# A change to a kernel

A Trainium2 kernel in raw Bass. Each change is traced through the code before it is run; then its result is given, and at the end why.

## The inputs

From the reference program:

~~~python
D_MODEL = 1024
BATCH = 1
SEQ = 128
DEPTH = 2
DEC_BATCH = 1
DEC_SEQ = 512
PAST_LEN = 128
GRID_W = 64
CHUNK = 128
EPS = 1e-6
GMLP_GROUPS = 4
GMLP_W = 256
CONV_W = 256
CONV_K = 31
RET_HEADS = 4
RET_DK = 64
RET_DV = 64
RET_W = RET_HEADS * RET_DV
MLA_HEADS = 4
MLA_Q_LORA = 192
MLA_KV_LORA = 128
MLA_NOPE = 64
MLA_ROPE = 32
MLA_V = 64
MLA_W = MLA_HEADS * MLA_V
MIX_W = GMLP_W + CONV_W + RET_W + MLA_W
ROPE_THETA = 10000.0
N_EXPERTS = 16
EXPERT_FF = 1024
EC_CAPACITY = 2
IN_SIZES = (GMLP_W, GMLP_W, CONV_W, CONV_W, RET_HEADS * RET_DK, RET_HEADS * RET_DK, RET_W, RET_W, RET_W, MLA_Q_LORA, MLA_KV_LORA, MLA_ROPE)
IN_W = sum(IN_SIZES)
F32 = jnp.float32
kernel_name = 'hybrid_prefix_diffusion_trunk'
~~~

The reference program's inputs, by name, type and shape:

~~~text
x_prompt: float32 [1, 128, 1024]
x_sample: float32 [1, 512, 1024]
cache_mla_ckv: float32 [1, 2, 128, 128]
cache_mla_kpe: float32 [1, 2, 128, 32]
state_ret: float32 [1, 2, 2, 4, 64, 64]
c: float32 [1, 1024]
c_ctx: float32 [1024]
w_mod: float32 [2, 1024, 6144]
b_mod: float32 [2, 6144]
norm1_g: float32 [2, 1024]
w_in: float32 [2, 1024, 2656]
sg_norm_g: float32 [2, 256]
sg_w: float32 [2, 4, 128, 128]
sg_b: float32 [2, 4, 128]
conv_w: float32 [2, 31, 256]
conv_b: float32 [2, 256]
conv_ln_g: float32 [2, 256]
conv_ln_b: float32 [2, 256]
conv_pw: float32 [2, 256, 256]
ret_decay_f: float32 [2, 4]
ret_decay_b: float32 [2, 4]
ret_gn_g: float32 [2, 256]
q_norm_g: float32 [2, 192]
w_uq: float32 [2, 192, 384]
kv_norm_g: float32 [2, 128]
w_ukv: float32 [2, 128, 512]
w_out: float32 [2, 1024, 1024]
norm2_g: float32 [2, 1024]
router: float32 [2, 1024, 16]
w_gate: float32 [2, 16, 1024, 1024]
w_up: float32 [2, 16, 1024, 1024]
w_down: float32 [2, 16, 1024, 1024]
final_norm_g: float32 [1024]
~~~

## The kernel

This version passes the check below. Parts that the changes do not touch are left out, as marked.

~~~python
from contextlib import ExitStack
import concourse.bass as bass
from concourse import mybir
import numpy as np
F32 = mybir.dt.float32
ALU = mybir.AluOpType
ACT = mybir.ActivationFunctionType
AX = mybir.AxisListType
P = 128
D = 1024
KD = D // P
DEPTH = 2
TS, TP = 4, 1
NT = TS + TP
CTX = TS
NTOK = NT * P
NKEY = NTOK + P
SAMPLE, PROMPT = TS * P, TP * P
HEADS = 4
GW = 256
# ... lines 21 to 24 left out
CVAL = CROW - 2 * PAD
CPROMPT = SAMPLE + 2 * PAD
QL, KL, ROPE, NOPE, QK = 192, 128, 32, 64, 96
MLA_IN = QL + KL + ROPE
EXPERTS, FF = 16, 1024
KF = FF // P
CAPS, CAPP = 64, 16
PAIRS = EXPERTS // 2
HALFW = 512
QW = 256
STRIP = 32
# ... lines 36 to 121 left out
    if _k == "att_end":
        N_JOBS += [f"pv.{len(BLOCKS) - 1}"]
        T_JOBS += ["yd.0", "yd.1", "yd.p"]
for _jobs in (W_JOBS, T_JOBS, N_JOBS):
    if len(_jobs) % 2:
        _jobs.append("spare")
# ... lines 128 to 134 stand in the diff
LAST_JOB.update({("out", i): f"o.{i}.p" for i in range(4)})
LAST_JOB.update({("mod", i): f"mod.{i}" for i in range(24)})
PARAMS = dict(n1g=KD, n2g=KD, bmod=48, router=KD * STRIP, sgg=NG, convb=NG, lng=NG, lnb=NG, gng=NG, dec=12,
              convw=NG * TAPS, sgb=NG * P, sgw=HEADS * P, pw=NG * GW, qg=QL, kvg=KL, wuq=2 * HEADS * QK,
              wukv=HEADS * 2 * NOPE, cache=KL + ROPE, s0=2 * NG * NOPE)
CONSTS = dict(ident=P, mean=P, expo=2 * P, mask=2 * P, qpos=2 * P, kpos=2, cos=TS * ROPE,
              sin=TS * ROPE, iota=CAPS, eps=1, strips=2)
def spans(sizes):
    out, at = {}, 0
# ... lines 144 to 151 left out
START = 1
class Jobs:
    def __init__(self, jobs, moe, per_expert, done, out, ahead=0):
        self.at = {j: i for i, j in enumerate(jobs)}
        self.dense, self.layer, self.expert, self.done_sem, self.out_sem = len(jobs), len(jobs) + moe, per_expert, done, out
        self.ahead = ahead
        assert len(self.at) == len(jobs) and self.layer % 2 == 0 and per_expert % 2 == 0 and ahead % 2 == 0
# ... lines 159 to 162 left out
    def full(self, l, job, e=0):
        return l * self.layer + e * self.expert + self.index(job) + self.ahead
    def half(self, l, job, e=0):
        return l * (self.layer // 2) + e * (self.expert // 2) + self.index(job) // 2 + self.ahead // 2
    def claim(self, pe, l, job, e=0):
        pe.wait_ge(self.out_sem[self.buf(job)], START + self.half(l, job, e))
    def finish(self, ins):
        ins.then_inc(self.done_sem, 1)
    def wait(self, eng, l, job, e=0):
        eng.wait_ge(self.done_sem, START + self.full(l, job, e) + 1)
    def take(self, ins, job):
        ins.then_inc(self.out_sem[self.buf(job)], 1)
    def taken(self, eng, l, job, e=0):
        eng.wait_ge(self.out_sem[self.buf(job)], START + self.half(l, job, e) + 1)
    def layers_taken(self, eng, l):
        for s in self.out_sem:
            eng.wait_ge(s, START + l * (self.layer // 2) + self.ahead // 2)
    def layers_done(self, eng, l):
        eng.wait_ge(self.done_sem, START + l * self.layer + self.ahead)
    def start(self, eng):
        for s in (self.done_sem, *self.out_sem):
            eng.sem_inc(s, START)
class Chain:
    def __init__(self, eng, sem, per_layer):
        self.eng, self.sem, self.per_layer = eng, sem, per_layer
        self.base, self.n = 0, 0
    def start_layer(self, l, before=0):
        self.base, self.n = l * self.per_layer + before, 0
    def mark(self, ins):
        ins.then_inc(self.sem, 1)
        self.n += 1
        return self.n
    def wait(self, n):
        self.eng.wait_ge(self.sem, self.base + n)
# ... lines 197 to 202 left out
def build(nc, io):
    ctx = ExitStack()
    with ctx:
        def sb(name, n):
            return ctx.enter_context(nc.sbuf_tensor(name, [P, n], F32))[:, :]
        def sem(name):
            return ctx.enter_context(nc.semaphore(name))
# ... lines 210 to 216 left out
        xn = carve(xn_r, 0, NT, D)
        yT = carve(xn_r, 0, KD, NTOK)
        h_r = sb("ht", KD * NTOK)
# ... lines 220 to 229 left out
        def con(name, *dims, parts=(0, P)):
            return carve(con_r, CAT[name][0], *(dims or (CONSTS[name],)), parts=parts)
        ident, mean_w = con("ident"), con("mean")
# ... lines 233 to 247 left out
        ss, std, rstd = small(NT), small(NT), small(NT)
# ... lines 249 to 252 left out
        ss_unit = lgt[:, 0:2, :].rearrange("p a b -> p (a b)")[:, 0:NT * 4].rearrange("p (t u) -> p t u", t=NT)
# ... lines 254 to 323 left out
        hm, hmp = moe(h_r, HALFW), moe(par_r, QW)
        hmT, hmpT = moe(h_r, HALFW // P, P), moe(h_r, QW // P, P)
        Sp = moe(h_r, 2, CAPP)
        Spw = moe(h_r, 4, 2, CAPP)
        Gp = moe(h_r, P)
        S = moe(par_r, TS, 2, CAPS)
        Sw = moe(par_r, TS, 2, CAPS)
        G = moe(par_r, 2, TS * P)
        xeT = moe(par_r, KD, 2, CAPS)
        work = carve(h_r, D + QW + 2 * NT * EXPERTS, NTOK, parts=(0, EXPERTS))
        cum = carve(par_r, KEPT + QW + 2 * TS * 2 * CAPS, NTOK, parts=(0, EXPERTS))
        psW = ctx.enter_context(nc.psum_tensor("wide", [P, 2, 1024], F32))[:, :, :]
        psT = ctx.enter_context(nc.psum_tensor("turned", [P, 2, 512], F32))[:, :, :]
        psN = ctx.enter_context(nc.psum_tensor("narrow", [P, 2, 512], F32))[:, :, :]
        W = Jobs(W_JOBS, 0, 0, sem("wide_done"), [sem("wide_out0"), sem("wide_out1")])
        T = Jobs(T_JOBS, T_MOE, T_PAIR, sem("turned_done"), [sem("turned_out0"), sem("turned_out1")])
        N = Jobs(N_JOBS, 0, 0, sem("narrow_done"), [sem("narrow_out0"), sem("narrow_out1")], 2 * MOD_FIRST)
        assert N_JOBS[-1] == f"modc.{MOD_FIRST - 1}"
        s_consts, s_x, s_cond = sem("consts_landed"), sem("x_landed"), sem("cond_landed")
        s_params = sem("params_landed")
        s_unit = [sem(f"unit_landed{i}") for i in range(NSTREAM)]
        s_slot = [sem(f"slot_landed{i}") for i in range(RING)]
        s_gu_used, s_dn_used = sem("gateup_used"), sem("down_used")
        s_cond_ready, s_passed = sem("cond_ready"), sem("waits_passed")
        s_dve = sem("vector_step")
        s_mixed = sem("spatial_out")
        s_unit_sq, s_ss, s_rstd, s_xn_act = sem("unit_squares"), sem("squares_added"), sem("rstd_ready"), sem("xn_by_scalar")
        s_sq, s_std, s_xn, s_scale = sem("squares_ready"), sem("std_ready"), sem("xn_ready"), sem("scale_ready")
        s_mss, s_mstd, s_lat, s_qrot = sem("latent_squares"), sem("latent_std"), sem("latents_ready"), sem("queries_rotated")
        s_ctx_out = sem("ctx_stored")
        s_pads, s_sig, s_conv, s_csq = sem("pads_ready"), sem("conv_gate"), sem("conv_ready"), sem("conv_squares")
        s_cstd, s_crs, s_zin, s_z = sem("conv_std"), sem("conv_rstd"), sem("conv_normed"), sem("conv_silu")
        s_vss, s_vstd, s_vn = sem("spatial_squares"), sem("spatial_std"), sem("spatial_normed")
        s_nmax = sem("score_max")
        s_dec, s_dexp, s_dlog, s_lg = sem("decay_in"), sem("decay_exp"), sem("decay_log"), sem("log_decay")
        s_tab, s_msk = sem("decay_tables"), sem("masks_ready")
        s_kdk, s_qtd, s_sret = sem("k_decayed"), sem("q_decayed"), sem("states_ready")
        s_ocen, s_osq, s_ovar, s_ostd, s_yc = sem("ret_centred"), sem("ret_squares"), sem("ret_var"), sem("ret_std"), sem("ret_out")
        s_res, s_st_out = sem("residual_added"), sem("state_stored")
# ... lines 363 to 368 stand in the diff
        def bank(R, job, rows=P):
            return {id(W): psW, id(T): psT, id(N): psN}[id(R)][0:rows, R.buf(job), :]
        mod_h = io["w_mod"].rearrange("l (k p) n -> l p k n", p=P)
        in_h = io["w_in"].rearrange("l (k p) n -> l p k n", p=P)
        out_h = io["w_out"].rearrange("l (k p) n -> l p k n", p=P)
        down_h = io["w_down"].rearrange("l e (k p) n -> l e p k n", p=P)
# ... lines 375 to 380 left out
        def _(sp):
            for R, _jobs in RINGS:
                R.start(sp)
            for s in (s_silu, s_hm):
                sp.sem_inc(s, START)
            sp.dma_start(sT.rearrange("p k s -> p (k s)"), io["cond"]).then_inc(s_cond, 16)
            sp.dma_start(con_r, io["consts"]).then_inc(s_consts, 16)
            sp.dma_start(x[:, 0:TS, :], io["x_sample"][0].rearrange("(t p) d -> p t d", p=P)).then_inc(s_x, 16)
            sp.dma_start(x[:, CTX, :], io["x_prompt"][0]).then_inc(s_x, 16)
            sp.wait_ge(s_consts, 16)
            def load_unit(l, n):
# ... lines 392 to 405 left out
                src = {"mod": mod_h, "in": in_h, "out": out_h}[kind][bass.ds(at, 1), :, :, lo:lo + w]
                sp.dma_start(stream[:, n % NSTREAM, :, 0:w], src.rearrange("l p k n -> (l p) k n")).then_inc(s_unit[n % NSTREAM], 16)
            def load_gateup(l, e, k):
                for i, w in enumerate(("w_gate", "w_up")):
                    src = io[w][bass.ds(l, 1), bass.ds(e, 1), k * P:(k + 1) * P, :]
                    sp.dma_start(ring[:, k, i, :], src.rearrange("l e p n -> (l e p) n")).then_inc(s_slot[k], 16)
            def load_down(l, e, j):
                src = down_h[bass.ds(l, 1), bass.ds(e, 1), :, 2 * j:2 * j + 2, :]
                sp.dma_start(ring[:, KD + j, :, :], src.rearrange("l e p k n -> (l e p) k n")).then_inc(s_slot[KD + j], 16)
# ... lines 415 to 442 left out
            sp.dma_start(stream_r[:, 0:D], io["final_g"].partition_broadcast(P)).then_inc(s_fg, 16)
            sp.wait_ge(s_y, NT)
            sp.dma_start(io["y_sample"][0].rearrange("(t p) d -> p t d", p=P), xn[:, 0:TS, :]).then_inc(s_ystored, 16)
            sp.dma_start(io["y_prompt"][0], xn[:, CTX, :]).then_inc(s_ystored, 16)
            sp.wait_ge(s_ystored, 32)
        @block.tensor
        def _(pe):
# ... lines 450 to 482 left out
            def norm(l, which):
                for k in range(KD):
                    job = f"{which}.{k}"
                    if k == 0:
                        pe.wait_ge(s_xn_act, (2 * l + (which == "norm2") + 1) * ACT_TILES)
                        pe.wait_ge(s_xn, (2 * l + (which == "norm2")) * (NT - ACT_TILES) + TS - ACT_TILES)
                    o = bank(T, job)
                    transposes(l, job, [(o[:, t * P:(t + 1) * P], xn[:, t, k * P:(k + 1) * P]) for t in range(TS)])
                for i in range(2):
                    job = f"{which}.{KD + i}"
                    if i == 0:
                        pe.wait_ge(s_xn, (2 * l + (which == "norm2") + 1) * (NT - ACT_TILES))
# ... lines 495 to 671 left out
            def retention(l):
# ... lines 673 to 693 left out
                def ret_out(t):
# ... lines 695 to 699 left out
                    for half in range(2):
                        T.claim(pe, l, f"ro.{t}.{half}")
                        p = slice(half * 64, half * 64 + 64)
                        for d in range(2):
                            for c in range(NG):
# ... lines 705 to 707 left out
                                if t != CTX:
                                    first = t == (0 if d == 0 else TS - 1)
# ... lines 710 to 777 left out
            def rows_g2(l):
                W.claim(pe, l, "g2.s")
                o = bank(W, "g2.s")
                for k in range(KD):
                    ins = mm(o[:, k * P:(k + 1) * P], modT[:, 5 * KD + k, 1:2].broadcast_to([P, P]), ident, start=True, stop=True)
                W.finish(ins)
                W.claim(pe, l, "g2.p")
                o = bank(W, "g2.p")
                for j in range(QW // P):
                    for q in range(4):
                        col = modT[:, 5 * KD + q * (QW // P) + j, 0:1].broadcast_to([P, STRIP])
                        ins = mm(o[q * STRIP:(q + 1) * STRIP, j * P:(j + 1) * P], col, ident, start=True, stop=True)
                W.finish(ins)
            def gather(l, e, at, parts):
                for job, i in zip(at, parts):
                    T.claim(pe, l, job, e)
                    o = bank(T, job)
                    if i < 2:
                        for k in range(4):
                            for t in range(TS):
                                ins = mm(o[:, k * P:(k + 1) * P], xn[:, t, (4 * i + k) * P:(4 * i + k + 1) * P], S[:, t].rearrange("p x c -> p (x c)"), start=(t == 0), stop=(t == TS - 1))
                    else:
                        for k in range(KD):
                            ins = mm(o[:, k * STRIP:(k + 1) * STRIP], xn[:, CTX, k * P:(k + 1) * P], Sp.rearrange("p x c -> p (x c)"), start=True, stop=True)
# ... lines 802 to 815 stand in the diff
                    def lat():
                        for w in range(2):
                            for h in range(2):
                                ins = mm(psW[h * 64:(h + 1) * 64, 0, w * HALFW:(w + 1) * HALFW], xeT[:, k, i, :], ring[:, k, w, h * HALFW:(h + 1) * HALFW], start=(k == 0), stop=(k == KD - 1))
                        return ins
                    def con_():
                        for w in range(2):
                            for q in range(4):
                                ins = mm(psW[q * STRIP:(q + 1) * STRIP, 1, w * QW:(w + 1) * QW], xpT[:, k, 2 * i:2 * i + 2, :].rearrange("p x c -> p (x c)"),
                                         ring[:, k, w, q * QW:(q + 1) * QW], start=(k == 0 and w == 0), stop=(k == KD - 1 and w == 1))
                        return ins
# ... lines 827 to 843 stand in the diff
                    def lat():
                        h_, j = divmod(k, HALFW // P)
                        for c in range(2):
                            h = c ^ i
# ... lines 848 to 853 stand in the diff
                                     start=(k == 0 and i == 0), stop=(k == KF - 1 and i == 1))
                        return ins
                    for part in ((lat, con_) if k % 2 == 0 else (con_, lat)):
# ... lines 857 to 869 stand in the diff
                    if t == CTX:
                        p = slice(half * 64, half * 64 + 64)
                        ins = mm(bank(T, at + j), Gp[p, :], yep[p, :], start=True, stop=True)
                    else:
# ... lines 874 to 902 stand in the diff
            with pe.Fori(0, DEPTH) as l:
                unit_no[0] = 0
                for s in STEPS:
                    kind, _, arg = s.partition(":")
                    if s == STEPS[1]:
                        pe.wait_ge(s_params, 16 * l + 16)
# ... lines 909 to 912 left out
                    elif kind == "in":
                        if arg == "mla":
                            for k in range(KD + 2):
                                T.taken(pe, l, f"norm1.{k}") if k >= KD else None
                            token_major(l, None, jobs=(("mla_a.s", range(TS)), ("mla_a.p", [CTX])))
                            token_major(l, None, width=MLA_B, jobs=(("mla_b", range(NT)),))
# ... lines 919 to 965 left out
                for R, jobs in RINGS:
                    if "spare" in R.at:
                        R.claim(pe, l, "spare")
                        R.finish(mm(bank(R, "spare")[:, 0:2], ident, ident[:, 0:2], start=True, stop=True))
                n0 = l * PAIRS
                pe.wait_ge(s_S, n0 + 1)
                gather(l, 0, range(GATHERED), range(GATHERED))
# ... lines 973 to 975 left out
                with pe.Fori(1, PAIRS - 1) as e:
                    pair(l, e, n0 + e, False, False)
                pair(l, PAIRS - 1, n0 + PAIRS - 1, False, True)
        @block.scalar
        def _(act):
            A = nc.scalar.activation
# ... lines 982 to 992 stand in the diff
                for t in range(ACT_TILES):
                    A(xn[:, t, :], x[:, t, :], ACT.Identity, scale=rstd[:, t:t + 1]).then_inc(s_xn_act, 1)
            def norm_out(l, which, scale, shift):
                act.wait_ge(s_scale, 2 * l + (2 if which == "norm2" else 1))
                for k in range(0, KD, 2):
                    out(T, l, f"{which}.{k}", hT[:, k, 0:SAMPLE], bank(T, f"{which}.{k}"), scale=scale[:, k, 1:2], bias=shift[:, k, 1:2])
                job = f"{which}.{KD}"
                T.wait(act, l, job)
                for k in range(4):
                    ins = A(hT[:, k, SAMPLE:NTOK], bank(T, job)[:, k * P:(k + 1) * P], ACT.Identity, scale=scale[:, k, 0:1], bias=shift[:, k, 0:1])
# ... lines 1003 to 1005 left out
            def mod_out(l, u):
                job = f"modc.{u}"
                N.wait(act, l, job)
                for c in range(NG):
                    j = NG * u + c
                    kw = dict(bias=par("bmod")[:, j:j + 1]) if u >= MOD_FIRST else {}
                    ins = A(modT[:, j, :], bank(N, job)[:, 2 * c:2 * c + 2], ACT.Identity, **kw)
# ... lines 1013 to 1028 left out
            def decays(l):
                A(lgt[:, 0, :], par("dec"), ACT.Exp, scale=float(np.log(2.0))).then_inc(s_dexp, 1)
                act.wait_ge(s_dec, l + 1)
                A(lgt[:, 4, :], lgt[:, 1, :], ACT.Ln).then_inc(s_dlog, 1)
            def ret_tables(l):
# ... lines 1034 to 1037 left out
                for d in range(2):
                    for c in range(NG):
                        for half in range(2):
                            h = 2 * c + half
                            A(masks[:, d, half, c * P:(c + 1) * P], con("expo", 2, P)[:, d, :], ACT.Exp, scale=lg[:, d * HEADS + h:d * HEADS + h + 1])
                        ins = A(qdec[:, d, c, :], con("qpos", 2, P)[:, d, :], ACT.Exp, scale=lg[:, 8 + NG * d + c:9 + NG * d + c])
                ins.then_inc(s_tab, 1)
            def softmax_exp(l, i):
# ... lines 1046 to 1051 left out
                if h == "ctx":
                    for h in range(HEADS):
                        ins = A(prob[:, i % 2, h * P:(h + 1) * P], o[:, h * P:(h + 1) * P], ACT.Exp, scale=ATT_SCALE, bias=nmax[:, i % 2, h:h + 1], accum_out=rsum[:, i % 2, h:h + 1])
                else:
                    ins = A(prob[:, i % 2, :], o[:, 0:NTOK], ACT.Exp, scale=ATT_SCALE, bias=nmax[:, i % 2, 0:1], accum_out=rsum[:, i % 2, 0:1])
                W.take(ins, job)
            def last_prob_out(l, i):
                if BLOCKS[i][0] == "ctx":
                    return
                if i >= 2:
                    N.wait(act, l, f"pv.{i - 2}")
                out(T, l, f"pt.{i}b", probT[:, i % 2, 4 * P:5 * P], bank(T, f"pt.{i}b")[:, 0:P])
# ... lines 1064 to 1074 stand in the diff
                    kind, _, arg = s.partition(":")
                    if kind == "mod":
                        modulation(l, *map(int, arg.split("-")))
                    elif kind == "norm1":
                        normalised(2 * l)
                        norm_out(l, "norm1", A1, modT[:, 0:KD, :])
                    elif kind == "in":
# ... lines 1082 to 1085 left out
                        elif arg == "ca":
                            for c in range(NG):
                                job = f"ca.{c}"
                                W.wait(act, l, job)
                                A(glu[:, c, PAD:PAD + SAMPLE], bank(W, job)[:, 0:SAMPLE], ACT.Identity)
                                W.take(A(glu[:, c, CPROMPT + PAD:CPROMPT + PAD + PROMPT], bank(W, job)[:, SAMPLE:NTOK], ACT.Identity), job)
# ... lines 1092 to 1094 left out
                        elif arg in ("u", "rq", "rk"):
                            dst = dict(u=uT, rq=qT, rk=kT)[arg]
# ... lines 1097 to 1102 left out
                        elif arg == "vg":
                            rows_out(l, "vg", vg)
                            act.wait_ge(s_vss, l + 1)
                            A(vstd, vss, ACT.Sqrt, scale=1.0 / GW, bias=con("eps")).then_inc(s_vstd, 1)
# ... lines 1107 to 1110 left out
                        if arg == "mla":
                            act.wait_ge(s_mss, l + 1)
                            A(mstd[:, 0, :], mss[:, 0, :], ACT.Sqrt, scale=1.0 / QL, bias=con("eps"))
                            A(mstd[:, 1, :], mss[:, 1, :], ACT.Sqrt, scale=1.0 / KL, bias=con("eps")).then_inc(s_mstd, 1)
                    elif kind == "latents":
# ... lines 1116 to 1125 left out
                        for i, (lo, hi) in enumerate(((0, 512), (512, NKEY))):
                            src = bank(T, f"kpe.{i}")[NOPE:QK, 0:hi - lo].unsqueeze(1).broadcast_to([ROPE, HEADS, hi - lo])
                            out(T, l, f"kpe.{i}", khT[NOPE:QK, :, lo:hi], src)
                    elif kind == "mla_q":
                        for j, n in enumerate((2, 2, 1)):
                            src = bank(W, f"q.{j}").rearrange("p (t n) -> p t n", t=2)[:, 0:n, 0:HEADS * QK]
# ... lines 1132 to 1140 left out
                    elif kind == "conv_mean":
                        W.taken(act, l, "mean")
                        A(csq, cscr, ACT.Square).then_inc(s_csq, 1)
                    elif kind == "conv_var":
                        out(N, l, "var", cstd, bank(N, "var")[:, 0:NT], ACT.Sqrt, bias=con("eps"))
                        W.taken(act, l, "cstd")
                        for c in range(NG):
                            A(zT[:, c, :], cscr[:, c, :], ACT.Silu, scale=par("lng")[:, c:c + 1], bias=par("lnb")[:, c:c + 1]).then_inc(s_z, 1)
# ... lines 1149 to 1163 left out
                    elif kind == "retention":
                        for t in range(NT):
                            out(N, l, f"kv.{t}", kvs[:, t], bank(N, f"kv.{t}")[:, 0:2 * NG * NOPE].rearrange("p (d n) -> p d n", d=2)) if t == CTX else None
                            if t != CTX:
# ... lines 1168 to 1170 left out
                                N.take(A(kvs[:, t].rearrange("p d n -> p (d n)")[:, lo:hi], bank(N, f"kv.{t}")[:, lo:hi], ACT.Identity), f"kv.{t}")
                        N.taken(act, l, f"kv.{CTX}")
                        for d in range(2):
                            dst = io["new_state"][0, bass.ds(l, 1), d].rearrange("l (c f) k e -> (l f k) c e", f=2)
                            act.dma_start(dst, kvs[:, CTX, d].rearrange("p (c e) -> p c e", c=NG)).then_inc(s_st_out, 16)
                        def ret_std(t):
                            act.wait_ge(s_ovar, l * NT + t + 1)
                            A(rdev[:, t, :], rvar[:, t, :], ACT.Sqrt, scale=1.0 / NOPE, bias=con("eps")).then_inc(s_ostd, 1)
                        for t in range(NT):
# ... lines 1180 to 1182 left out
                            A(osq[:, t, :], otok[:, t, :], ACT.Square).then_inc(s_osq, 1)
# ... lines 1184 to 1187 left out
                    elif kind == "out":
                        u = int(arg)
                        act.wait_ge(s_res, 8 * l + 2 * u + 2)
                        if u:
                            act.wait_ge(s_unit_sq, 4 * l + u)
                        for t in range(NT):
# ... lines 1194 to 1201 stand in the diff
                        N.wait(act, l, "logits")
                        A(lgT[:, 0:P], bank(N, "logits")[:, 0:P], ACT.Identity)
                        N.take(A(lgT[0:STRIP, P:2 * P], bank(N, "logits", STRIP)[:, P:2 * P], ACT.Identity), "logits")
                        T.taken(act, l, "logits.t")
                        A(aff, aff, ACT.Exp).then_inc(s_lexp, 1)
                    elif kind == "rows_g2":
                        out(W, l, "g2.s", g2b, bank(W, "g2.s"))
                        out(W, l, "g2.p", g2q, bank(W, "g2.p")[:, 0:QW])
                out(T, l, "slots", slotT, bank(T, "slots")[:, 0:NT * EXPERTS].rearrange("p (t e) -> p t e", t=NT))
                for i, (R, jobs) in enumerate(RINGS):
                    if "spare" in R.at:
                        out(R, l, "spare", spare[:, i], bank(R, "spare")[:, 0:2])
                def take_all(e, job, dst, src):
                    T.wait(act, l, job, e)
                    T.take(A(dst, src, ACT.Identity), job)
                def gathered(e, at, parts):
                    scale, shift = A2, modT[:, 3 * KD:4 * KD, :]
                    for job, i in zip(at, parts):
                        T.wait(act, l, job, e)
                        o = bank(T, job)
                        for k in (range(4 * i, 4 * i + 4) if i < 2 else range(KD)):
                            if i < 2:
                                dst, src, s_ = xeT[:, k].rearrange("p x c -> p (x c)"), o[:, (k % 4) * P:(k % 4 + 1) * P], 1
                            else:
                                dst, src, s_ = xpT[:, k, 0:4:3, :], o[:, k * STRIP:(k + 1) * STRIP].rearrange("p (x c) -> p x c", x=2), 0
                            ins = A(dst, src, ACT.Identity, scale=scale[:, k, s_:s_ + 1], bias=shift[:, k, s_:s_ + 1])
                        T.take(ins, job)
                def silu(m):
# ... lines 1230 to 1265 stand in the diff
                for t in range(ACT_TILES, NT):
                    V.tensor_scalar(xn[:, t, :], x[:, t, :], rstd[:, t:t + 1], None, ALU.mult).then_inc(s_xn, 1)
            def scales(l, dst, sc, gain):
                V.scalar_tensor_tensor(dst, sc, 1.0, gain.unsqueeze(2).broadcast_to([P, KD, 2]), ALU.add, ALU.mult).then_inc(s_scale, 1)
            def norm_out(l, which, scale, shift):
                dve.wait_ge(s_scale, 2 * l + (2 if which == "norm2" else 1))
                for k in range(1, KD, 2):
                    job = f"{which}.{k}"
                    T.wait(dve, l, job)
                    T.take(V.tensor_scalar(hT[:, k, 0:SAMPLE], bank(T, job), scale[:, k, 1:2], shift[:, k, 1:2], ALU.mult, ALU.add), job)
                job = f"{which}.{KD + 1}"
                T.wait(dve, l, job)
                for k in range(4):
                    ins = V.tensor_scalar(hT[:, 4 + k, SAMPLE:NTOK], bank(T, job)[:, k * P:(k + 1) * P], scale[:, 4 + k, 0:1], shift[:, 4 + k, 0:1], ALU.mult, ALU.add)
                T.take(ins, job)
            def decays(l):
                dve.wait_ge(s_dexp, l + 1)
                y, u, d, z, ln, lg = (lgt[:, i, :] for i in range(6))
                V.tensor_scalar(u, y, -1.0, 1.0, ALU.mult, ALU.add).then_inc(s_dec, 1)
                dve.wait_ge(s_dec, l + 1)
                link(V.tensor_scalar(d, u, -1.0, None, ALU.add))
# ... lines 1287 to 1294 left out
                V.tensor_scalar(kd[:, HEADS:2 * HEADS], lg[:, HEADS:2 * HEADS], con("kpos")[:, 1:2], None, ALU.mult).then_inc(s_lg, 1)
            def latents(l):
# ... lines 1297 to 1300 left out
                V.tensor_reduce(mss[:, 1, :], lat_sq[:, :, QL:QL + KL], AX.X, ALU.add).then_inc(s_mss, 1)
# ... lines 1302 to 1316 left out
            def rotate_queries(l):
# ... lines 1318 to 1327 left out
                V.tensor_tensor(q, q, rot_q, ALU.add).then_inc(s_qrot, 1)
# ... lines 1329 to 1334 left out
            def taps(l):
# ... lines 1336 to 1338 left out
                for k in range(TAPS):
                    for c in range(NG):
                        src = glu[:, c, k:k + CVAL]
# ... lines 1342 to 1350 left out
            def spatial_norm(l):
# ... lines 1352 to 1356 left out
                V.tensor_reduce(vss, sq, AX.X, ALU.add).then_inc(s_vss, 1)
# ... lines 1358 to 1370 left out
            def mix_out(l):
# ... lines 1372 to 1374 left out
                for c in range(NG):
                    job = f"mix.{c}"
                    W.wait(dve, l, job)
                    src = bank(W, job)[:, 0:NTOK].rearrange("p (t n) -> p t n", t=NT)
                    dst = yT[:, c, :].rearrange("p (t n) -> p t n", t=NT)
# ... lines 1380 to 1383 left out
            def score_max(l, i):
# ... lines 1385 to 1388 left out
                src = o[:, 0:HEADS * P].rearrange("p (h n) -> p h n", h=HEADS) if h == "ctx" else o[:, 0:NTOK]
# ... lines 1390 to 1401 left out
            def values_out(l, i):
# ... lines 1403 to 1405 left out
                if h == "ctx":
                    src = bank(N, f"pv.{i}")[:, 0:GW].rearrange("p (h n) -> p h n", h=HEADS)
# ... lines 1408 to 1444 left out
            def centre(l, t):
# ... lines 1446 to 1448 left out
                V.scalar_tensor_tensor(heads(t), rsums[:, t, :].unsqueeze(2).broadcast_to([P, 8, NOPE]), 1.0 / NOPE, heads(t), ALU.mult, ALU.add).then_inc(s_ocen, 1)
# ... lines 1450 to 1453 left out
            def ret_finish(l, t):
# ... lines 1455 to 1461 left out
                V.tensor_tensor(yct[:, t, :].rearrange("p (c f e) -> p f c e", c=NG, f=2), o[:, :, 0], o[:, :, 1], ALU.add).then_inc(s_yc, 1)
# ... lines 1463 to 1476 left out
            def residual(l, u):
# ... lines 1478 to 1481 left out
                for which, s_, tiles, n in (("s", 1, slice(0, TS), TS), ("p", 0, slice(CTX, NT), 1)):
# ... lines 1483 to 1489 left out
                    V.tensor_tensor(x[:, tiles, lo:hi], x[:, tiles, lo:hi], tmp, ALU.add).then_inc(s_res, 1)
# ... lines 1491 to 1513 left out
            def select(l, e):
                code = slotT[:, :, bass.ds(e * 2, 2)]
                V.tensor_tensor(S, con("iota").unsqueeze(1).unsqueeze(1).broadcast_to([P, TS, 2, CAPS]), code[:, 0:TS].unsqueeze(3).broadcast_to([P, TS, 2, CAPS]), ALU.is_equal)
                V.tensor_tensor(Sp, con("iota")[:, 0:CAPP].unsqueeze(1).broadcast_to([P, 2, CAPP]), code[:, CTX].unsqueeze(2).broadcast_to([P, 2, CAPP]), ALU.is_equal).then_inc(s_S, 1)
            def weigh(l, e, n):
                gates_ = aff[:, :, bass.ds(e * 2, 2)]
                for x_ in range(2):
                    V.tensor_tensor(Sw[:, :, x_, :], S[:, :, 1 - x_, :], gates_[:, 0:TS, 1 - x_:2 - x_].broadcast_to([P, TS, CAPS]), ALU.mult).then_inc(s_swap, 1)
                dve.wait_ge(s_swap, 2 * n + 2)
                V.tensor_tensor(S, S, gates_[:, 0:TS].unsqueeze(3).broadcast_to([P, TS, 2, CAPS]), ALU.mult)
                V.tensor_tensor(Spw, Sp.unsqueeze(1).broadcast_to([P, 4, 2, CAPP]), gates_[:, CTX].unsqueeze(1).unsqueeze(3).broadcast_to([P, 4, 2, CAPP]), ALU.mult).then_inc(s_weighed, 1)
            def hidden(m):
                for i, (h, up) in enumerate(((hm, psW[:, 0, HALFW:2 * HALFW]), (hmp, psW[:, 1, QW:2 * QW]))):
                    dve.wait_ge(s_silu, START + 2 * m + i + 1)
                    V.tensor_tensor(h, h, up, ALU.mult).then_inc(s_hm, 1)
            def rows_out(m, i):
                dve.wait_ge(s_dn_used, 4 * m + 4)
                for c in range(2):
                    h = c ^ i
                    p = slice(c * 64, c * 64 + 64)
                    V.tensor_tensor(ye[p, h, :], psN[p, h, :], g2b[p, h * HALFW:(h + 1) * HALFW], ALU.mult).then_inc(s_ye, 1)
                if i:
                    for q in range(4):
                        p = slice(q * STRIP, (q + 1) * STRIP)
                        ins = V.tensor_tensor(yep[p, (q % 2) * QW:(q % 2 + 1) * QW], psW[p, 1, HALFW:HALFW + QW], g2q[p, :], ALU.mult)
                    ins.then_inc(s_yep, 1)
            def combined(l, e, at):
                for j in range(COMBINE):
                    half, t = divmod(j, NT)
                    xs = x[:, t, half * HALFW:(half + 1) * HALFW]
                    T.wait(dve, l, at + j, e)
                    T.take(V.tensor_tensor(xs, xs, bank(T, at + j), ALU.add), at + j)
# ... lines 1546 to 1565 stand in the diff
            with dve.Fori(0, DEPTH) as l:
                l_[0] = l
                chain.start_layer(l)
                normalised(l, 2 * l, True)
                dve.wait_ge(s_params, 16 * l + 16)
                decays(l)
                for s in STEPS:
                    kind, _, arg = s.partition(":")
                    if kind == "norm1":
                        for u in (MOD_FIRST - 2, MOD_FIRST - 1):
                            N.taken(dve, l, before(N, f"modc.{u}"))
                        link(V.tensor_tensor(modT[:, 0:2 * KD, :], modT[:, 0:2 * KD, :], par("bmod")[:, 0:2 * KD].unsqueeze(2).broadcast_to([P, 2 * KD, 2]), ALU.add))
# ... lines 1578 to 1611 left out
                    elif kind == "norm2":
                        dve.wait_ge(s_unit_sq, 4 * l + 4)
                        V.tensor_reduce(ss, ss_unit, AX.X, ALU.add).then_inc(s_ss, 1)
# ... lines 1615 to 1627 left out
                select(l, 0)
                T.wait(dve, l, GATHERED - 1)
                dve.wait_ge(s_S, l * PAIRS + 1)
                settle(dve)
                weigh(l, 0, l * PAIRS)
                for j in ("g2.s", "g2.p"):
                    W.taken(dve, l, j)
                dve.wait_ge(s_zeros, l + 1)
                settle(dve)
                pair(l, 0, l * PAIRS, True, False)
# ... lines 1638 to 1643 stand in the diff
            dve.wait_ge(s_fg, 16)
            for t in range(NT):
                V.scalar_tensor_tensor(xn[:, t, :], x[:, t, :], rstd[:, t:t + 1], stream_r[:, 0:D], ALU.mult, ALU.mult).then_inc(s_y, 1)
        @block.gpsimd
        def _(pool):
            Q = nc.gpsimd
            with pool.Fori(0, DEPTH) as l:
# ... lines 1651 to 1670 left out
                Q.memset(zeroed, 0.0).then_inc(s_zeros, 1)
# ... lines 1672 to 1716 left out
    for half in range(2):
# ... lines 1718 to 1733 left out
def kernel(**inputs):
# ... lines 1735 to 1744 left out
    io = {k: nc.dram_tensor(k, v.shape, F32, kind="ExternalInput").ap() for k, v in arrays.items()}
    for name, shape in _OUT_SHAPES:
        io[name] = nc.dram_tensor(name, shape, F32, kind="ExternalOutput").ap()
# ... lines 1748 to 1750 left out
~~~

## The check

Each version is built for the chip and then run in the instruction-level simulator with its race detector on. The run must end, and the outputs must be finite and agree with the reference within bounds. A version can fail by a data race, a semaphore race, a deadlock, NaN or inf, wrong values, a read of memory that it has not written, or a refusal by the build. The simulator fills memory that was never written with NaN and refuses most reads of bytes that still belong to an earlier tile.

## Change 1, to the kernel above

~~~diff
--- before.py
+++ after.py
@@ -128,7 +128,9 @@
 GATHERED = 3
 FRONT = GATHERED
 COMBINE = NT * 2
-T_PAIR = 2 + 3 + GATHERED + 2 + COMBINE
+SELECT, NEXT = FRONT, FRONT + 3
+COMBINED = NEXT + GATHERED
+T_PAIR = COMBINED + COMBINE - FRONT
 T_MOE = FRONT + PAIRS * T_PAIR - GATHERED
 LAST_JOB = {("in", g): (f"{g}.p" if g in TOKEN_MAJOR else f"{g}.1") for g in IN_AT}
 LAST_JOB[("in", "mla_a")], LAST_JOB[("in", "mla_b")] = "mla_a.p", "mla_b"
@@ -363,6 +365,8 @@
         s_lexp, s_aff = sem("logit_exp"), sem("affinity_ready")
         s_slotcode = sem("slotcode_ready")
         s_zeros, s_S, s_swap, s_weighed = sem("strips_zeroed"), sem("select_ready"), sem("selection_swapped"), sem("selection_weighed")
+        s_turned, s_hT = sem("hidden_turned"), sem("hidden_turned_out")
+        s_half_sq = sem("half_squares")
         s_silu, s_hm, s_ye, s_yep = sem("silu_ready"), sem("hidden_ready"), sem("latent_rows_out"), sem("context_rows_out")
         s_y, s_ystored, s_fg = sem("y_ready"), sem("y_stored"), sem("final_gain_landed")
         RINGS = ((W, W_JOBS), (T, T_JOBS), (N, N_JOBS))
@@ -802,14 +806,14 @@
                     T.finish(ins)
             def turn_selection(l, e, n):
                 pe.wait_ge(s_weighed, n + 1)
-                for job, src in ((FRONT + 2, S), (FRONT + 3, Sw)):
+                for job, src in ((SELECT, S), (SELECT + 1, Sw)):
                     T.claim(pe, l, job, e)
                     o = bank(T, job)
                     for t in range(TS):
                         ins = nc.tensor.transpose(o[:, t * P:(t + 1) * P], src[:, t].rearrange("p x c -> p (x c)"), ident)
                     T.finish(ins)
-                T.claim(pe, l, FRONT + 4, e)
-                T.finish(nc.tensor.transpose(bank(T, FRONT + 4)[:, 0:P], Spw.rearrange("p q x c -> p (q x c)"), ident))
+                T.claim(pe, l, SELECT + 2, e)
+                T.finish(nc.tensor.transpose(bank(T, SELECT + 2)[:, 0:P], Spw.rearrange("p q x c -> p (q x c)"), ident))
             def gate_up(l, m, i):
                 for k in range(KD):
                     pe.wait_ge(s_slot[k], (m + 1) * 32)
@@ -827,17 +831,14 @@
                     for part in ((lat, con_) if k % 2 == 0 else (con_, lat)):
                         ins = part()
                     ins.then_inc(s_gu_used, 1)
-            def turn_hidden(l, e, m, at):
-                for job, src, n in ((at, hm, HALFW // P), (at + 1, hmp, QW // P)):
-                    pe.wait_ge(s_hm, START + 2 * m + 1 + job - at)
-                    T.claim(pe, l, job, e)
-                    o = bank(T, job)
+            def turn_hidden(m):
+                for i, (src, dst, n) in enumerate(((hm, psW[:, 0, 0:HALFW], HALFW // P), (hmp, psW[:, 1, 0:QW], QW // P))):
+                    pe.wait_ge(s_hm, START + 2 * m + 1 + i)
                     for j in range(n):
-                        ins = nc.tensor.transpose(o[:, j * P:(j + 1) * P], src[:, j * P:(j + 1) * P], ident)
-                    T.finish(ins)
-            def down(l, e, m, i, at):
-                for job in (at, at + 1):
-                    T.taken(pe, l, job, e)
+                        ins = nc.tensor.transpose(dst[:, j * P:(j + 1) * P], src[:, j * P:(j + 1) * P], ident)
+                    ins.then_inc(s_turned, 1)
+            def down(m, i):
+                pe.wait_ge(s_hT, 2 * m + 1)
                 for k in range(KF):
                     if k % 2 == 0:
                         pe.wait_ge(s_slot[KD + k // 2], (m + 1) * 16)
@@ -848,6 +849,8 @@
                             ins = mm(psN[c * 64:(c + 1) * 64, h, :], hmT[:, j, h_ * 64:(h_ + 1) * 64], ring[:, KD + k // 2, k % 2, h * HALFW:(h + 1) * HALFW], start=(k == 0), stop=(k == KF - 1))
                         return ins
                     def con_():
+                        if k == 0:
+                            pe.wait_ge(s_hT, 2 * m + 2)
                         q_, j = divmod(k, QW // P)
                         for q in range(4):
                             ins = mm(psW[q * STRIP:(q + 1) * STRIP, 1, HALFW:HALFW + QW], hmpT[:, j, q_ * STRIP:(q_ + 1) * STRIP], ring[:, KD + k // 2, k % 2, q * QW:(q + 1) * QW],
@@ -857,13 +860,13 @@
                         ins = part()
                     if k % 2:
                         ins.then_inc(s_dn_used, 1)
-            def combine(l, e, n, turned, at):
-                for job in (turned - 1, turned):
-                    T.taken(pe, l, job, e)
-                for j in range(COMBINE):
+            def combine(l, e, n, select, at, jobs):
+                if 0 in jobs:
+                    for job in (select + 1, select + 2):
+                        T.taken(pe, l, job, e)
+                    pe.wait_ge(s_ye, 4 * n + 4)
+                for j in jobs:
                     half, t = divmod(j, NT)
-                    if j == 0:
-                        pe.wait_ge(s_ye, 4 * n + 4)
                     if j == CTX:
                         pe.wait_ge(s_yep, n + 1)
                     T.claim(pe, l, at + j, e)
@@ -874,29 +877,28 @@
                         ins = mm(bank(T, at + j), G[:, half, t * P:(t + 1) * P], ye[:, half, :], start=True, stop=True)
                     T.finish(ins)
             def pair(l, e, n, first, last):
-                for job in ((1, 2) if first else (FRONT + 6, FRONT + 9)):
-                    T.taken(pe, l, job if first else job - T_PAIR, e)
+                for job in ((1, 2) if first else (NEXT + 1 - T_PAIR, NEXT + 2 - T_PAIR)):
+                    T.taken(pe, l, job, e)
                 if not first:
                     pe.wait_ge(s_hm, START + 4 * n)
                 gate_up(l, 2 * n, 0)
-                if not first:
-                    combine(l, e, n - 1, FRONT + 4 - T_PAIR, FRONT + 10 - T_PAIR)
-                turn_hidden(l, e, 2 * n, FRONT)
+                for part in range(2):
+                    if not first:
+                        combine(l, e, n - 1, SELECT - T_PAIR, COMBINED - T_PAIR, range(part * NT, part * NT + NT))
+                    if part == 0:
+                        turn_hidden(2 * n)
                 turn_selection(l, e, n)
-                down(l, e, 2 * n, 0, FRONT)
-                pe.wait_ge(s_hm, START + 4 * n + 2)
+                down(2 * n, 0)
                 gate_up(l, 2 * n + 1, 1)
-                at = FRONT + 5
                 if not last:
                     pe.wait_ge(s_S, n + 2)
-                    gather(l, e, (at, at + 1), (0, 1))
-                    at += 2
-                turn_hidden(l, e, 2 * n + 1, at)
+                    gather(l, e, (NEXT,), (0,))
+                turn_hidden(2 * n + 1)
                 if not last:
-                    gather(l, e, (at + 2,), (2,))
-                down(l, e, 2 * n + 1, 1, at)
+                    gather(l, e, (NEXT + 1, NEXT + 2), (1, 2))
+                down(2 * n + 1, 1)
                 if last:
-                    combine(l, e, n, FRONT + 4, at + 2)
+                    combine(l, e, n, SELECT, COMBINED - GATHERED, range(COMBINE))
             pe.wait_ge(s_consts, 16)
             pe.wait_ge(s_cond_ready, 1)
             modulation(-1, 0, MOD_FIRST)
@@ -982,11 +984,14 @@
             def out(R, l, job, dst, src, func=ACT.Identity, **kw):
                 R.wait(act, l, job)
                 R.take(A(dst, src, func, **kw), job)
-            def norm_squares(n):
-                for t in range(NT):
-                    ins = A(xn[:, t, :], x[:, t, :], ACT.Square, accum_out=ss[:, t:t + 1])
-                ins.then_inc(s_sq, 1)
-                act.wait_ge(s_sq, n + 1)
+            def half_squares(j):
+                half, t = divmod(j, NT)
+                c = slice(half * HALFW, (half + 1) * HALFW)
+                ins = A(xn[:, t, c], x[:, t, c], ACT.Square, accum_out=ss_unit[:, t, half:half + 1])
+                if j == COMBINE - 1:
+                    ins.then_inc(s_half_sq, 1)
+            def norm_std(n):
+                act.wait_ge(s_ss, n + 1)
                 A(std, ss, ACT.Sqrt, scale=1.0 / D, bias=con("eps")).then_inc(s_std, 1)
             def normalised(n):
                 act.wait_ge(s_rstd, n + 1)
@@ -1064,11 +1069,12 @@
             act.wait_ge(s_cond, 16)
             A(sT.rearrange("p k s -> p (k s)"), sT.rearrange("p k s -> p (k s)"), ACT.Silu).then_inc(s_cond_ready, 1)
             act.wait_ge(s_consts, 16)
+            act.wait_ge(s_x, 32)
+            for j in range(COMBINE):
+                half_squares(j)
             modulation(-1, 0, MOD_FIRST)
-            act.wait_ge(s_x, 32)
             with act.Fori(0, DEPTH) as l:
-                T.layers_taken(act, l)
-                norm_squares(l)
+                norm_std(2 * l)
                 act.wait_ge(s_params, 16 * l + 16)
                 decays(l)
                 for s in STEPS:
@@ -1194,8 +1200,7 @@
                             ins = A(squares[:, t, :], x[:, t, u * GW:(u + 1) * GW], ACT.Square, accum_out=ss_unit[:, t, u:u + 1])
                         ins.then_inc(s_unit_sq, 1)
                     elif kind == "norm2":
-                        act.wait_ge(s_ss, l + 1)
-                        A(std, ss, ACT.Sqrt, scale=1.0 / D, bias=con("eps")).then_inc(s_std, 1)
+                        norm_std(2 * l + 1)
                         normalised(2 * l + 1)
                         norm_out(l, "norm2", A2, modT[:, 3 * KD:4 * KD, :])
                     elif kind == "router":
@@ -1230,36 +1235,42 @@
                     act.wait_ge(s_gu_used, (m + 1) * KD)
                     A(hm, psW[:, 0, 0:HALFW], ACT.Silu).then_inc(s_silu, 1)
                     A(hmp, psW[:, 1, 0:QW], ACT.Silu).then_inc(s_silu, 1)
-                def hidden_out(e, at):
-                    take_all(e, at, hmT.rearrange("p j c -> p (j c)"), bank(T, at))
-                    take_all(e, at + 1, hmpT.rearrange("p j c -> p (j c)"), bank(T, at + 1)[:, 0:QW])
+                def hidden_out(m):
+                    act.wait_ge(s_turned, 2 * m + 1)
+                    A(hmT.rearrange("p j c -> p (j c)"), psW[:, 0, 0:HALFW], ACT.Identity).then_inc(s_hT, 1)
+                    act.wait_ge(s_turned, 2 * m + 2)
+                    A(hmpT.rearrange("p j c -> p (j c)"), psW[:, 1, 0:QW], ACT.Identity).then_inc(s_hT, 1)
                 def pair(e, n, last):
                     silu(2 * n)
-                    hidden_out(e, FRONT)
+                    hidden_out(2 * n)
                     for d in range(2):
-                        take_all(e, FRONT + 2 + d, G[:, d, :], bank(T, FRONT + 2 + d))
-                    take_all(e, FRONT + 4, Gp, bank(T, FRONT + 4)[:, 0:P])
+                        take_all(e, SELECT + d, G[:, d, :], bank(T, SELECT + d))
+                    take_all(e, SELECT + 2, Gp, bank(T, SELECT + 2)[:, 0:P])
                     silu(2 * n + 1)
-                    at = FRONT + 5
                     if not last:
-                        gathered(e, (at, at + 1), (0, 1))
-                        at += 2
-                    hidden_out(e, at)
+                        gathered(e, (NEXT,), (0,))
+                    hidden_out(2 * n + 1)
                     if not last:
-                        gathered(e, (at + 2,), (2,))
-                act.wait_ge(s_zeros, l + 1)
+                        gathered(e, (NEXT + 1, NEXT + 2), (1, 2))
                 gathered(0, range(GATHERED), range(GATHERED))
                 with act.Fori(0, PAIRS - 1) as e:
                     pair(e, l * PAIRS + e, False)
                 pair(PAIRS - 1, l * PAIRS + PAIRS - 1, True)
-            T.layers_taken(act, DEPTH)
-            norm_squares(DEPTH)
+                for j in range(COMBINE):
+                    T.taken(act, l, COMBINED - GATHERED + j, PAIRS - 1)
+                    half_squares(j)
+            norm_std(2 * DEPTH)
         @block.vector
         def _(dve):
             V = nc.vector
             chain = Chain(dve, s_dve, DVE_LINKS)
             link, mark = chain.link, chain.mark
+            def add_squares(l):
+                dve.wait_ge(s_half_sq, l + 1)
+                V.tensor_reduce(ss, ss_unit[:, :, 0:2], AX.X, ALU.add).then_inc(s_ss, 1)
             def normalised(l, n, first):
+                if first:
+                    add_squares(l)
                 dve.wait_ge(s_std, n + 1)
                 V.reciprocal(rstd, std).then_inc(s_rstd, 1)
                 dve.wait_ge(s_rstd, n + 1)
@@ -1546,20 +1557,20 @@
             def pair(l, e, n, first, last):
                 hidden(2 * n)
                 if not first:
-                    combined(l, e, FRONT + 10 - T_PAIR)
+                    combined(l, e, COMBINED - T_PAIR)
                 if not last:
-                    T.wait(dve, l, FRONT + 4, e)
+                    T.wait(dve, l, SELECT + 2, e)
                     settle(dve)
                     select(l, e + 1)
                 rows_out(2 * n, 0)
                 hidden(2 * n + 1)
                 if not last:
-                    T.wait(dve, l, FRONT + 9, e)
+                    T.wait(dve, l, NEXT + 2, e)
                     settle(dve)
                     weigh(l, e + 1, n + 1)
                 rows_out(2 * n + 1, 1)
                 if last:
-                    combined(l, e, FRONT + 7)
+                    combined(l, e, COMBINED - GATHERED)
             l_ = [0]
             dve.wait_ge(s_consts, 16)
             dve.wait_ge(s_x, 32)
@@ -1638,6 +1649,7 @@
                 with dve.Fori(1, PAIRS - 1) as e:
                     pair(l, e, l * PAIRS + e, False, False)
                 pair(l, PAIRS - 1, l * PAIRS + PAIRS - 1, False, True)
+            add_squares(DEPTH)
             dve.wait_ge(s_std, 2 * DEPTH + 1)
             V.reciprocal(rstd, std).then_inc(s_dve, 1)
             dve.wait_ge(s_dve, DEPTH * DVE_LINKS + 1)
~~~

### Trace

1. Hunks in order.
- Constants: `SELECT`=3, `NEXT`=6, `COMBINED`=9, `T_PAIR` 20 becomes 16; turned-hidden jobs leave ring T.
- New semaphores `s_turned`, `s_hT`, `s_half_sq`.
- PE `turn_selection`: job names only.
- PE `turn_hidden`/`down`: transposes go into psW[:,0,0:512] and psW[:,1,0:256]; waits on `s_hT`.
- PE `combine`: split by `jobs`. PE `pair`: combine in two parts round `turn_hidden`; gathers 1 and 2 after it; the `s_hm` wait before `gate_up(2n+1)` goes.
- ACT: `norm_squares` becomes `half_squares` (into ss_unit) and `norm_std`; `T.layers_taken` goes.
- ACT MoE: `hidden_out` reads psW; `act.wait_ge(s_zeros, l + 1)` goes; ten half squares at the layer's end.
- DVE: `add_squares`; job indices; a final `add_squares(DEPTH)`.

2. Does the T numbering still agree on three engines? T_PAIR = 9+10-3 = 16, T_MOE = 3+128-3 = 128, both even as `Jobs` asserts. Pair 0 uses 0-2 (first gather), 3-5, 6-8. Pair 1 combines at 16-7 = 9..18, selects at 19-21, gathers at 22-24. Pair 7 (base 112) combines at 105..114, selects at 115-117, and its last combine is 112+6 = 118..127. There is no gap and no overlap. PE issues T jobs in that order; ACT takes selections and gathers, DVE takes combines, at matching names. `pair` waits taken on 7 and 8 relative to the pair before; job 6 shares the buffer of 8, so the count covers it.

3. psW reuse. Banks: psW[:,0,0:512] latent gate, [:,0,512:1024] latent up, [:,1,0:512] context gate and up, [:,1,512:768] context down. Can a transpose strike a bank that ACT or DVE is reading? `pe.wait_ge(s_hm, START + 2 * m + 1 + i)` comes after DVE's product, which itself waited for `s_silu` of that part. For i=1, m=0 the value is START+2: both products are done, so the gate/up context bank is quiet. ACT reads only after `s_turned` 2m+1 or 2m+2. The values at m=0 are 1 and 2, at m=15 they are 31 and 32; each is reached by one transpose group.

4. Who protects those banks from the next `gate_up`? `down` waits `s_hT` 2m+1 at entry and 2m+2 in `con_` at k=0, both before `gate_up` in PE order. The removed `s_hm` wait of START+4n+2 is the same number that `turn_hidden(2n)` awaits at i=1. hmT is overwritten by ACT only after a transpose that PE issued behind the preceding `down`; the Trainium skill's tensor engine page says matmuls complete in program order. The context down sum spans i=0 and i=1 in its own bank, so the transposes' clearing of bits in the neighbouring banks leaves it alone, by the PSUM page's zero-region rule.

5. Deadlock in a middle pair n: PE runs `gate_up(2n)`, combine jobs 0-4, `turn_hidden(2n)`, combine 5-9. DVE runs `hidden(2n)` then `combined`. DVE needs silu, which needs only the gate_up already issued. PE's third combine claim waits for DVE, which proceeds. ACT runs silu, hidden_out, selections, silu, gather 0, hidden_out, gathers 1-2, matching PE. In the last pair the skipped gathers are skipped on ACT too. No cycle.

6. Combine operands: jobs 0-4 contain 0, so both selection waits and `s_ye` 4(n-1)+4 = 4n stand in part 0; j=4 waits `s_yep`. Jobs 5-9 follow. DVE overwrites ye only after `combined` waited for all ten. S is overwritten by `select` after SELECT+2 is done and weighed in place after NEXT+2 is done, so the reordered gathers have finished reading it.

7. Norm chain. Initial half squares make `s_half_sq` 1; each layer's end adds one; `add_squares(l)` awaits l+1, and the last awaits 3, which is reached. `s_ss` now counts 2 a layer: `norm_std(2l)` awaits 2l+1, `norm_std(2l+1)` awaits 2l+2. `s_std` still reaches 2*DEPTH+1. ss_unit lives in lgt[:,0:2], which `decays` overwrites: ACT does so after `norm_std` waited on `s_ss`, DVE after `s_std`. Closed.

8. Half squares write xn and read x at the layer's end. `T.taken(act, l, COMBINED - GATHERED + j, PAIRS - 1)` orders each x half after DVE's final add into that same (half, t), and after the PE job, hence after the gathers that read xn. ACT's start-up wait for `s_x` needs only SP's DMAs, already issued.

9. The removed `act.wait_ge(s_zeros, l + 1)`. Pool does `Q.memset(zeroed, 0.0).then_inc(s_zeros, 1)`. What is zeroed? The carving is left out, but the readers tell. `gathered` fills `xpT[:, k, 0:4:3, :]`, slots 0 and 3 only, while `gate_up` reads `xpT[:, k, 2 * i:2 * i + 2, :]`, thus slots 0-1 or 2-3. Slots 1 and 2 have no printed writer except the memset. Likewise yep gets half its columns per strip while combine reads all 512. So zeroed evidently spans xpT and yep.

10. Does anything still order the memset against PE's read of xpT? In the passing kernel ACT waited for zeros, then took jobs 0-2; PE's `T.taken` on 1 and 2 inherited the order. After the change ACT's take follows only `T.wait`, from PE's gather, from `s_S`, from DVE `select(l, 0)`. DVE's own `dve.wait_ge(s_zeros, l + 1)` stands after select and weigh, directly before its `pair`, so `s_S` does not carry it. PE's first `gate_up` waits on taken jobs and `s_slot` only. `hidden(0)` comes after that gate_up.

11. Could unseen lines carry it? PE's lines 973-975 must hold the call of pair 0, which leaves two lines; Pool's lines round the memset could also feed the slot codes. Neither is visible, so neither closes the question. If the memset covers whole xpT, ACT's writes to slots 0 and 3 are unordered against it as well. In layer 1, a late memset could also erase gathered columns.

12. Weighing: ring numbering, PSUM reuse, norm counts and deadlock close. One fault stands out on the printed lines: xpT is written by Pool's memset and accessed by ACT and PE with the only printed ordering wait deleted. Timing would usually put the memset first, so values may be right, but the race detector would report the unordered pair. The forecast is a data race, with the remaining doubt resting on the omitted PE and Pool lines.

Verdict before the run: it fails with a data race (chance of passing: 36 in 100).

### Result

The version failed with a data race.

~~~text
RaceCondition: Single-core race (core 0)
WRITE(ht) without proper synchronization with prior op WRITE(ht) which is Pool instruction #16, but this WRITE is only synchronized with Pool instructions through #15.
Prior Instruction I-7448 :  PL Memset out=[dt.float32@ht_set+2464:[[5120, 128], [1, 1024]]] mode=Const constant=0  update:S[strips_zeroed]++1
Current Instruction I-5485 : ACT Activation wait:S[turned_done]>=R[Activation_tmp_5482] out=[dt.float32@ht_set+2976:[[5120, 128], [48, 2], [1, 16]]] in=[dt.float32@turned_set:[[1024, 128], [1, 32]], dt.float32@mod_cols_set+48:[[96, 128], [1, 1]], dt.float32@scale2_set:[[16, 128], [1, 1]], 0] func=ActivationFunctionType.Identity 
~~~

## Trying a fix

Steps 9 to 11 found it. ACT's stride-48 write of two 16-column runs at `ht`+2976 is `xpT[:, k, 0:4:3, :]` in `gathered`. It lies inside Pool's 1024-column memset at 2464. ACT covers Pool only through #15, so the deleted `s_zeros` wait must return.

~~~diff
--- before.py
+++ after.py
@@ -1253,4 +1253,5 @@
                     if not last:
                         gathered(e, (NEXT + 1, NEXT + 2), (1, 2))
+                act.wait_ge(s_zeros, l + 1)
                 gathered(0, range(GATHERED), range(GATHERED))
                 with act.Fori(0, PAIRS - 1) as e:
~~~

`s_zeros` reaches `l + 1` with each layer's memset, so ACT's first gather now follows it. PE inherits that order through its taken waits on jobs 1 and 2 before `gate_up`, and DVE keeps its own wait. The restored wait held no deadlock in the passing kernel. The remaining risk is a hidden second fault in the norm chain or the `psW` reuse, or a left-out wait on `s_sq`, which no printed line raises now. Chance of passing: 86 in 100.

The patched version passed the check.

The run confirms that the restored wait cures the race and that no second fault shows in the check; the patched version was not run on a chip. It gives up one deletion of the change. It also holds gather parts 0 and 1 back, though they write `xeT`, not `xpT`; a wait just ahead of part 2 would be the narrower place, untested. The forecast's left-out wait on `s_sq` was a guess, and no such deadlock appeared.

## Why change 1 failed

The Trainium skill's architecture page gives the rule: engines run in parallel and synchronise only through semaphores. Before the change ACT's own wait ordered its gather writes, and through its takes PE's first `gate_up`, behind the memset. On a chip, a late memset could erase gathered columns, and an early `gate_up` could read slot 1 unzeroed (not run).

The trace in hindsight. The forecast of a data race was right. Step 10 decided it: `s_S` does not carry the `s_zeros` order, because DVE waits only after `select` and `weigh`. It put PE's read in front; the message names ACT's write, which step 11 added under an "if".

Step 9 inferred the extent of `zeroed` from its readers; the message confirms that it covers `xpT`, while its reach over `yep` stays likely. Step 11 left open whether unseen PE and Pool lines ordered the pair; for ACT's write, the message settles that none did; it does not speak of PE's read. "Timing would usually put the memset first" in step 12 was a guess. In the patched version PE's read is ordered through ACT's takes.

To carry over. When a change deletes a semaphore wait, list every access that the wait ordered, on its own engine and through later increments, and check that some other wait still orders each of them behind the same work; one on another engine counts only if it comes before the increment that is passed on.
